# A change to a kernel

A Trainium2 kernel in raw Bass. Each change is traced through the code before it is run; then its result is given, and at the end why.

## The inputs

From the reference program:

~~~python
D_MODEL = 2048
BATCH = 1
SEQ = 512
DEPTH = 1
DEC_BATCH = 8
DEC_SEQ = 8
PAST_LEN = 4096
PAGE_SIZE = 128
N_META = 16
MIX_WIDTH = D_MODEL
GDN_HEAD_DIM = 128
GDN_HEADS = (MIX_WIDTH // 2) // GDN_HEAD_DIM
GDN_KEY_W = GDN_HEADS * GDN_HEAD_DIM
GDN_VAL_W = GDN_HEADS * GDN_HEAD_DIM
HG_HEAD_DIM = 128
HG_EXPAND = 128
HG_HEADS = (MIX_WIDTH - GDN_VAL_W) // HG_HEAD_DIM
HG_KEY_W = HG_HEADS * HG_EXPAND
HG_VAL_W = HG_HEADS * HG_HEAD_DIM
CONV_W = 4
CHUNK = 64
D_FF = 4 * D_MODEL
EPS = 1e-6
SPLIT_SIZES = (GDN_KEY_W, GDN_KEY_W, GDN_VAL_W, GDN_VAL_W, GDN_HEADS, GDN_HEADS,
               HG_KEY_W, HG_KEY_W, HG_VAL_W, HG_VAL_W)
N_IN = 2 * GDN_KEY_W + 2 * GDN_VAL_W + 2 * GDN_HEADS + 2 * HG_KEY_W + 2 * HG_VAL_W
kernel_name = "hymba_gdn_hgrn2_decoder_step"
_drawn_inputs = setup_inputs
def setup_inputs(seed: int = 0) -> dict:
    key = jax.random.key(seed)
    ks = jax.random.split(key, 20)
    f32 = jnp.float32
    nrm = lambda k, shape, s: jax.random.normal(k, shape, f32) * s
    dt = jnp.exp(jax.random.uniform(ks[9], (DEPTH, GDN_HEADS), f32)
                 * (math.log(0.1) - math.log(0.001)) + math.log(0.001))
    return {
        "x_prompt": nrm(ks[0], (BATCH, SEQ, D_MODEL), 1.0),
        "x_sample": nrm(ks[1], (DEC_BATCH, DEC_SEQ, D_MODEL), 1.0),
        "state_gdn_conv": nrm(ks[2], (DEPTH, DEC_BATCH, CONV_W - 1, 3 * GDN_KEY_W), 1.0),
        "state_gdn": nrm(ks[3], (DEPTH, DEC_BATCH, GDN_HEADS, GDN_HEAD_DIM, GDN_HEAD_DIM), 0.1),
        "state_hgrn": nrm(ks[4], (DEPTH, DEC_BATCH, HG_HEADS, HG_EXPAND, HG_HEAD_DIM), 0.5),
        "meta_tokens": nrm(ks[5], (N_META, D_MODEL), 1.0),
        "norm1_w": 1.0 + nrm(ks[6], (DEPTH, D_MODEL), 0.02),
        "w_in": nrm(ks[7], (DEPTH, D_MODEL, N_IN), D_MODEL ** -0.5),
        "conv_w": nrm(ks[8], (DEPTH, CONV_W, 3 * GDN_KEY_W), 0.5),
        "a_log": jnp.log(jax.random.uniform(ks[10], (DEPTH, GDN_HEADS), f32, 1.0, 16.0)),
        "dt_bias": dt + jnp.log(-jnp.expm1(-dt)),
        "gdn_norm_w": 1.0 + nrm(ks[11], (DEPTH, GDN_HEAD_DIM), 0.02),
        "hgrn_lb": nrm(ks[12], (DEPTH, HG_KEY_W), 0.1),
        "hgrn_norm_w": 1.0 + nrm(ks[13], (DEPTH, HG_HEAD_DIM), 0.02),
        "w_out": nrm(ks[14], (DEPTH, MIX_WIDTH, D_MODEL), MIX_WIDTH ** -0.5),
        "norm2_w": 1.0 + nrm(ks[15], (DEPTH, D_MODEL), 0.02),
        "w_up": nrm(ks[16], (DEPTH, D_MODEL, D_FF), D_MODEL ** -0.5),
        "w_down": nrm(ks[17], (DEPTH, D_FF, D_MODEL), D_FF ** -0.5),
        "final_norm_w": 1.0 + nrm(ks[18], (D_MODEL,), 0.02),
    }
def setup_inputs(seed=0):
    import zlib
    import numpy as np
    out = dict(_drawn_inputs(seed))
    spreads = {}
    factors = {'gdn_norm_w': 6.81, 'hgrn_norm_w': 6.804, 'norm2_w': 3.26, 'final_norm_w': 2.834}
    for name, (base, spread) in spreads.items():
        noise = np.random.default_rng([zlib.crc32(name.encode()), seed]).standard_normal(out[name].shape)
        drawn = base * np.exp(spread * noise) if base else spread * noise
        out[name] = __import__('jax').numpy.asarray(drawn.astype(out[name].dtype))
    for name, factor in factors.items():
        out[name] = (out[name] * factor).astype(out[name].dtype)
    return out
~~~

## The kernel

This version passes the check below. Parts that the changes do not touch are left out, as marked.

~~~python
from contextlib import ExitStack
import concourse.bass as bass
from concourse import mybir
F32 = mybir.dt.float32
F32R = mybir.dt.float32r
U8 = mybir.dt.uint8
ALU = mybir.AluOpType
ACT = mybir.ActivationFunctionType
AX = mybir.AxisListType
P = 128
D = 2048
KT = D // P
SB, ST = 8, 8
NS, NM, NP_ = SB * ST, 16, 512
T0 = NS + NM
N = T0 + NP_
HALF = N // 2
NW = 5
# ... lines 19 to 29 left out
UK = 8
# ... lines 31 to 33 left out
LEVELS = [1, 2, 4, 8, 16, 32, 64]
# ... lines 35 to 39 left out
CHUNKS = UP_PAIRS // KP
PAIRS = UP_PAIRS + CHUNKS * KP
BLOCKS = 6
IN_UNITS = 2 + 16 * HEADS
OUT_U0 = IN_UNITS
OUT_T0 = 1 + 8 * HEADS
MLP_U0 = OUT_U0 + 2 * KT
K_ORDER = list(range(KT))
MIX_GROUPS = [(0, 4), (4, 7), (8, 12), (12, 15)]
UB = [0, 1, 2, 4, 5, 6, 7]
BLOCK_AT = [2, 3, 0, 1, 4, 5]
LATE_SPLITS = {"l2": (8,), "l4": (9,), "l8": (10,), "l16": (11,), "l32": (12,), "l64": (13,), "o": (14,), "out": (15,)}
SPLITS_HI = {"gates": (7,), **LATE_SPLITS}
SPLITS_LO = {"gates_b": (7,), **LATE_SPLITS}
EARLY = 8
EARLY_HI = {"turn_v": 0, "diag": 1, "l2": 2, "l8": 3, "l32": 4, "l64": 5}
EARLY_LO = {"turn_k": 0, "diag": 1, "l2": 2, "l8": 3, "l32": 4, "l64": 5}
FILL_TO = {"gates": 7, "turn_v": 11, "turn_k": 16, "diag": 20, "l1": 24, "l2": 29, "l4": 34, "l8": 39, "l16": 45, "l32": 51,
           "l64": 56, "o": 60, "out": 64, "st0": 71}
OUT_STEPS = ([(0, k) for k in range(KP - 1)] + [(1, k) for k in range(4)] + [(0, KP - 1)] + [(1, k) for k in range(4, KP)]
             + [(q, k) for q in range(2, EARLY) for k in range(KP)]
             + [(q, k) for q in range(EARLY, 2 * EARLY) for k in range(KP, KT)]
             + [(q, k) for q in range(2 * EARLY, EARLY + KT) for k in range(KT)])
PART_AT = [(0, 288), (11520, 288), (576, 288), (1152, 288), (10592, 288), (12200, 288), (12776, 288), (11168, 2184)]
F_ORDER = ([f"{i}_{k}" for k in range(KP - 1) for i in range(3)]
           + ["0_7", "1_7", "3a", "3b", "2_7", "4", "5a", "5b", "6"])
VEC_ROWS = 3 * KT + HEADS + 2
def unit_of(p, i):
    return MLP_U0 + FORMS * p + i
def form_no(name):
    return F_ORDER.index(name) + 1
def ev_no(p, n):
    return 6 * p + n if p < UP_PAIRS else 6 * UP_PAIRS + FORMS * (p - UP_PAIRS) + n
def ev_end(p):
    return ev_no(p, 6 if p < UP_PAIRS else FORMS)
def last_unit(q):
    return q if q < 2 * EARLY else 2 * (q - EARLY) + 1
def unit_order(h, i):
    return {13: 14, 14: 13}.get(i, i) if h == HEADS - 1 else i
def out_done(q):
    return OUT_U0 + last_unit(q) + 1
STEPS = PAIRS - UP_PAIRS
FIRST_FORMS = len(F_ORDER) + FORMS
def window(p):
    return [(p - UP_PAIRS + i) % UP_PAIRS for i in range(KP)]
def block_loads(n):
    p = n // 4
    return 2 if p >= UP_PAIRS and p - UP_PAIRS + KP > UP_PAIRS else 1
def block_count(n):
    return 16 * sum(block_loads(m) for m in range(n % BLOCKS, n + 1, BLOCKS))
def step_forms(t, group):
    return FIRST_FORMS + 2 * (t - 1) + 1 + group
def w0(c):
    return 0 if c == 0 else T0 + P * (c - 1)
def wn(c):
    return T0 if c == 0 else P
MASK_STEPS = 5 + 2 + 4 + 5 + 4 + 1 + len(LEVELS) * (3 + NW) + NW
def settle(eng, spare, steps, name, h):
    i = steps.names.index(name)
    if i or not isinstance(h, int) or h:
        eng.wait_ge(steps.sem, h * steps.n + i)
    steps.done(eng.tensor_tensor(spare[:, 0:1], spare[:, 1:2], spare[:, 1:2], ALU.add), name)
class Steps:
    def __init__(self, sem, names):
        self.sem, self.names, self.n = sem, list(names), len(names)
        self.next = 0
        assert len(set(self.names)) == self.n
    def done(self, ins, name):
        assert self.names[self.next % self.n] == name, (self.names[self.next % self.n], name)
        self.next += 1
        ins.then_inc(self.sem, 1)
    def wait(self, eng, name, h):
        eng.wait_ge(self.sem, h * self.n + (self.names.index(name) + 1))
def spread(stages, first, last):
    n = len(stages)
    return {s: first + (i * (last - first)) // max(n - 1, 1) for i, s in enumerate(stages)}
INV = [b for b in LEVELS if b > 1]
T_STEPS = [f"{s}{b}" for b in INV[:-1] for s in ("p", "tp", "t")]
GDN_STAGES = {"gates": 0, "conv_out": 4, "norms": 15, "rows": 16, "scores": 20, "turn_v": 21, "turn_k": 22, "ws0": 23,
              "turn_r0": 24,
# ... lines 120 to 127 stand in the diff
             "one_lb", "dt", "clamp", "abs", "soft", "g", "b", "e_arg", "cols"]
GDN_PE = (["conv_in", "conv_out", "norms", "scores", "turn_v", "turn_k", "ws0", "turn_r0", "t1"] + T_STEPS
          + ["p64", "tp64", "vn0", "o0", "st0"] + [f"{s}_{c}" for c in range(1, NW) for s in ("ws", "vn", "st", "o")]
          + ["stb", "out"])
GDN_ACT = (["exp", "ln", "sig", "conv_out", "zexp", "zln", "zsig", "decay", "square", "eb", "rln", "rexp", "vt", "r0", "t1"] + [f"{s}{b}" for b in INV[:-1] for s in ("p", "t")] + ["p64", "vn0"]
           + [f"{s}_{c}" for c in range(1, NW) for s in ("vn", "o")] + ["osq", "oln", "oexp"])
GDN_DVE = (["conv_in", "conv_0", "conv_1", "conv_2", "last", "diff", "clamp", "zclamp", "qkv", "zs", "dm", "vb", "kn",
            "kb", "qn", "keb", "qe", "at", "qkd", "tt0", "tt1", "kd", "o0s", "r0"] + ["t2", "t4", "t8", "sb_scale", "t16", "t32"]
# ... lines 136 to 148 stand in the diff
    with ctx:
        def sb(name, shape, dt=F32, stack=ctx):
            return stack.enter_context(nc.sbuf_tensor(name, shape, dt))
        def sem(name):
            return ctx.enter_context(nc.semaphore(name))
        xT_dram = nc.dram_tensor("xT_scratch", [D, N], F32, kind="Internal").ap().rearrange("(k p) n -> p k n", p=P)
        mix_dram = nc.dram_tensor("mix_scratch", [D, N], F32, kind="Internal").ap().rearrange("(k p) n -> p k n", p=P)
        rows_dram = nc.dram_tensor("rows_scratch", [2, HEADS, N], F32, kind="Internal").ap()
        u_dram = nc.dram_tensor("u_forms", [UP_PAIRS, FORMS + 1, P, TH], F32, kind="Internal").ap()
        x1_dram = nc.dram_tensor("x1_scratch", [KP, P, 4, TH], F32, kind="Internal").ap()
        with ExitStack() as s:
            y = sb("y", [P, NW, D], stack=s)
        with ExitStack() as s:
            forms_b = sb("forms_b", [P, 4, 2, KP, TH], F32R, stack=s)
        h_hi = sb("h_hi", [P, KT, N], F32R)
        h_lo = sb("h_lo", [P, KT, N], F32R)
        w_raw = sb("w_raw", [P, RAW, UK, P])
        w_hi = sb("w_hi", [P, 2, UK, P], F32R)
        w_lo = sb("w_lo", [P, 2, UK, P], F32R)
        ident = sb("ident", [P, P])
        ones = sb("ones", [P, P])
        vecs = sb("vecs_t", [P, VEC_ROWS])
        norm2_w, lb_raw = vecs[:, KT:2 * KT], vecs[:, 2 * KT:2 * KT + HEADS]
        gdn_w, hg_w = (vecs[:, 2 * KT + HEADS + i:2 * KT + HEADS + i + 1] for i in range(2))
        final_w = vecs[:, 2 * KT + HEADS + 2:VEC_ROWS]
        eps = sb("eps", [P, 1])
        pool_spare, dve_spare = sb("pool_spare", [1, 4]), sb("dve_spare", [1, 2])
        rstd = sb("rstd", [P, N])
        with ExitStack() as s:
            x_tok = sb("x_tok", [P, NW, D], stack=s)
            xT = sb("xT", [P, KT, N], stack=s)
            conv_rows = sb("conv_rows", [TAPS * 3 * HEADS, P], stack=s)
            vec_rows = sb("vec_rows", [VEC_ROWS, P], stack=s)
            ssq = sb("ssq", [P, NW, 4], stack=s)
            ssum = sb("ssum", [P, NW], stack=s)
        diag = x_tok[:, 0, 0:NW * P].rearrange("p (a b) -> p a b", a=NW)
        with ExitStack() as s:
            part_mem = sb("part_mem", [P, 15536], stack=s)
        with ExitStack() as s:
            tmp = sb("tmp", [P, 12200], stack=s)
            u = sb("u", [P, 3, UW], stack=s)
            gz = sb("gz", [P, N], stack=s)
            hq, hf, hv, hz, ho = (sb(n, [P, N], stack=s) for n in ("hq", "hf", "hv", "hz", "ho"))
            last = sb("last", [P, (SB + 1) * PRE, 3], stack=s)
            hist_out = sb("hist_out", [3 * (SB + 1) * PRE, P], stack=s)
            state = sb("state", [P, SB, P], stack=s)
            hstate = sb("hstate", [P, SB, P], stack=s)
            beta_rows = sb("beta_rows", [16, N], stack=s)
            b_rows = sb("b_rows", [16, N], stack=s)
            b_col = sb("b_col", [P, NW, 16], stack=s)
            e_col = sb("e_col", [P, NW, 16], stack=s)
            lb = sb("lb", [P, HEADS], stack=s)
            one_lb = sb("one_lb", [P, HEADS], stack=s)
            lb_tmp = sb("lb_tmp", [P, 2, HEADS], stack=s)
            conv_w = sb("conv_w_t", [P, TAPS, 3, HEADS], stack=s)
            hist_in = sb("hist_in", [3 * SB * PRE, P], stack=s)
            masks = sb("masks", [P, len(LEVELS), P], stack=s)
            pmask = sb("pmask", [P, len(LEVELS), NW * 64], U8, stack=s)
            imask = sb("imask", [P, NW, P], U8, stack=s)
            causal = sb("causal", [P, NW, P], stack=s)
            seq_rows = sb("seq_rows", [P, SB + 1], stack=s)
            run = sb("run", [P, N], stack=s)
            dt_bias = sb("dt_bias_c", [16, 1], stack=s)
            a_exp = sb("a_exp", [16, 1], stack=s)
        top = [0]
        def at(*shape):
            n = 1
            for d in shape:
                n *= d
            v = tmp[:, top[0]:top[0] + n]
            top[0] += n
            assert top[0] <= 12200
            return v if len(shape) == 1 else v.rearrange("p (a b) -> p a b", a=shape[0])
        conv = at(3, CW)
        gate = at(3, CW)
        qkv = at(3, N)
        rs = at(2, N)
        aT, qkd, xl, tm, tT = (at(NW, P) for _ in range(5))
        pc = at(NW, 64)
        vbt = at(4, P)
        kdt = at(NW, P)
# ... lines 230 to 235 left out
        eb, qe = (conv_f[:, i * N:i * N + N] for i in range(1, 3))
        qe_keb = tmp[:, 2 * N:2 * N + 2 * 3 * CW].rearrange("p (a n) -> p a n", a=2)
        kb, vb, keb = (gate_f[:, i * N:i * N + N] for i in range(3))
        vx = gate_f[:, 0:(SB + 1) * P].rearrange("p (a b) -> p a b", a=SB + 1)
        beta_row, b_row = (t.rearrange("p a b -> p (a b)")[:, 0:N] for t in (kdt, tT))
# ... lines 241 to 290 left out
        mx = ctx.enter_context(nc.psum_tensor("mx", [P, 4, 512], F32))
# ... lines 292 to 369 left out
        hpe, hact, hdve = (Steps(sem("hg_pe"), HG_PE), Steps(sem("hg_act"), HG_ACT), Steps(sem("hg_dve"), HG_DVE))
# ... lines 371 to 373 left out
        dset = Steps(sem("dve_settled"), ["diag"] + [f"l{b}" for b in LEVELS])
# ... lines 375 to 384 left out
        def _(sp):
# ... lines 386 to 400 left out
            def head(h):
                for i in range(16):
                    j = unit_order(h, i)
                    col = (0 if j < 8 else HG0) + (j % 8) // 2 * GK
                    k0 = UK * (j % 2)
                    src = (w_in[:, k0:k0 + UK, col + h * P:col + h * P + P] if isinstance(h, int)
                           else w_in[:, k0:k0 + UK, bass.ds(h * P + col, P)])
# ... lines 408 to 411 left out
            def out_load(v):
                m, k0 = (v % EARLY, UK * (v // EARLY)) if v < 2 * EARLY else (v // 2, UK * (v % 2))
                load(w_out[:, k0:k0 + UK, m * P:m * P + P], OUT_U0 + v, (OUT_U0 + v) % RAW)
# ... lines 415 to 419 left out
            def mix_load(i):
                k0, k1 = MIX_GROUPS[i]
                sp.dma_start(raw[:, k0:k1, 0:NS], mix_dram[:, k0:k1, 0:NS]).then_inc(s_mixin[i], 16)
                sp.dma_start(raw[:, k0:k1, NS:TN], mix_dram[:, k0:k1, T0:N]).then_inc(s_mixin[i], 16)
# ... lines 424 to 455 left out
            for i, (k0, k1) in enumerate(((4, 5), (5, KP))):
                for j in range(2):
                    rows = slice(2 * k0 + j, 2 * k1 + j - 1, 2)
                    sp.dma_start(x1_half(j, 0)[:, k0:k1, 0:NS], xT_dram[:, rows, 0:NS]).then_inc(s_xT[i], 16)
                    sp.dma_start(x1_half(j, 0)[:, k0:k1, NS:TH], xT_dram[:, rows, T0:NM + TH]).then_inc(s_xT[i], 16)
                    sp.dma_start(x1_half(j, 1)[:, k0:k1, :], xT_dram[:, rows, NM + TH:N]).then_inc(s_xT[i], 16)
# ... lines 462 to 525 left out
        def _(pool):
# ... lines 527 to 577 left out
            for i, b in enumerate(LEVELS):
# ... lines 579 to 604 left out
            def hist_load(h):
                gpe.wait(pool, "conv_in", h)
# ... lines 607 to 619 left out
            def gdn_side(h, first):
# ... lines 621 to 625 left out
                for b in INV:
# ... lines 627 to 631 left out
                    i = LEVELS.index(b)
# ... lines 633 to 637 left out
                gdve.wait(pool, f"sc_{NW - 1}", h)
# ... lines 639 to 645 left out
            def hg_side(h):
# ... lines 647 to 652 left out
                hdve.wait(pool, f"sc_{NW - 1}", h)
                settle(pool, pool_spare[:, 2:4], hset, "sc", h)
                pool.dma_start(state1_of("hgrn_prompt", h), hsc[:, NW - 1, :]).then_inc(s_hsc_out, 16)
                hdve.wait(pool, "y", h)
# ... lines 657 to 659 left out
                hdve.wait(pool, "sb", h)
# ... lines 661 to 728 left out
        def bank(i, a, n, rows=P):
# ... lines 730 to 737 left out
        def _(pe):
# ... lines 739 to 787 left out
            cdve.wait(pe, "diag", 0)
            cdve.wait(pe, "x15", 0)
            mm(bank(0, 0, T0), ones[:, :], diag[:, 0, 0:T0], start=True, stop=True)
            for c in range(1, NW):
                ins = mm(bank(0, w0(c), P) if c < 4 else bank(1, 0, P), ones[:, :], diag[:, c, :], start=True, stop=True)
# ... lines 793 to 812 left out
            def gdn(stage, h, first):
                W = lambda steps, name: steps.wait(pe, name, h)
                if stage == "gates":
                    pass
                elif stage == "conv_out":
                    W(gdve, "last")
                    if not first:
                        hdve.wait(pe, "sb", h - 1)
                    gpe.done(pe.transpose(bank(0, 0, P, 3 * (SB + 1) * PRE), last[:, :, :].rearrange("p q j -> p (q j)"),
                                          ident[:, :]), "conv_out")
                elif stage == "norms":
                    W(gact, "square")
                    W(gact, "conv_out")
                    if not first:
                        hact.wait(pe, "oln", h - 1)
# ... lines 828 to 838 left out
                elif stage == "turn_v":
                    W(gdve, "at")
                    gpe.done(turns(0, lambda c: win(vb, c), range(1, NW)), "turn_v")
                elif stage == "turn_k":
                    W(gdve, "qkd")
                    gpe.done(turns(2, lambda c: win(qkv[:, 1, :], c), range(NW)), "turn_k")
                elif stage == "ws0":
                    W(gdve, "qe")
# ... lines 847 to 855 left out
                elif stage == "t1":
                    W(gdve, "kd")
                    W(gdve, "tt1")
                    gpe.done(turns(2, lambda c: tT[:, c, :], range(NW)), "t1")
                elif stage[0] == "p" and stage != "p64":
                    b = int(stage[1:])
                    gpool.wait(pe, f"x{b}", h)
                    if b == 2:
                        W(gact, "t1")
                        W(gact, "vt")
# ... lines 866 to 872 left out
                elif stage[:2] == "tp" and stage != "tp64":
                    b = int(stage[2:])
                    W(gact, f"p{b}")
                    W(gact, "t1" if b == 2 else f"t{b // 2}")
                    W(gact, "r0")
                    for c in t_levels(b):
                        ins = mm(bank(1, 64 * c, 64), tT[:, c, :], pc[:, c, :], start=True, stop=True)
                    gpe.done(ins, stage)
                elif stage[0] == "t" and stage[1:].isdigit():
                    b = int(stage[1:])
                    W(gdve, f"t{b}")
                    if b > 2:
                        W(gact, f"t{b // 2}")
                    gpe.done(turns(2, lambda c: tm[:, c, :], t_levels(b)), stage)
                elif stage == "p64":
                    gpool.wait(pe, "x64", h)
                    W(gdve, "t32")
                    W(gact, "p32")
                    for c in range(1, NW):
                        ins = mm(bank(0, 64 * c, 64), xl[:, c, :], tm[:, c, 0:64], start=True, stop=True)
                    gpe.done(ins, "p64")
                elif stage == "tp64":
                    W(gact, "p64")
                    W(gact, "t32")
                    for c in range(1, NW):
                        ins = mm(bank(1, 64 * c, 64, 64), pc[:, c, :], tT[:, c, 64:P], start=True, stop=True)
                    gpe.done(ins, "tp64")
                elif stage == "vn0":
                    W(gact, "t32")
                    W(gdve, "tt64")
                    gpe.done(mm(bank(1, 384, P), tT[:, 0, :], r, start=True, stop=True), "vn0")
                elif stage == "st0":
                    W(gact, "vn0")
                    gpe.done(mm(bank(3, 0, T0), vn, qkd[:, 0, 0:T0], start=True, stop=True), "o0")
                    W(gdve, "vx0")
                    gpe.done(mm(bank(2, 0, P), kdt[:, 0, :], vx[:, SB, :], start=True, stop=True), "st0")
                elif stage == "stb":
                    W(gdve, "vx")
                    W(gdve, "sc_4")
                    W(gact, "vn_4")
                    for i in range(2):
                        ins = mm(bank(i, 0, 512), kdt[:, 0, :], vx[:, 4 * i:4 * i + 4, :], start=True, stop=True)
                    gpe.done(ins, "stb")
                elif stage[:2] == "ws":
                    c = int(stage[3:])
                    W(gdve, f"sc_{c - 1}")
                    gpe.done(mm(bank(0, P * (c - 1), P), win(keb, c), sc[:, (c - 1) % 2, :], start=True, stop=True), stage)
                elif stage[:2] == "vn":
                    c = int(stage[3:])
                    W(gdve, f"r_{c}")
                    gpe.done(mm(bank(1, P * (c - 1), P), tT[:, c, :], r, start=True, stop=True), stage)
                elif stage[:3] == "st_":
                    c = int(stage[3:])
                    W(gact, f"vn_{c}")
                    gpe.done(mm(bank(2, P * (c - 1), P), kdt[:, c, :], vn, start=True, stop=True), stage)
                    if c == 1:
                        W(gdve, "o0")
                    mm(bank(3, P * (c - 1), P), sc[:, (c - 1) % 2, :], win(qe, c), start=True, stop=False)
                    gpe.done(mm(bank(3, P * (c - 1), P), vn, qkd[:, c, :], start=False, stop=True), f"o_{c}")
                else:
                    assert stage == "out"
                    W(gact, "osq")
                    W(gdve, "sb")
                    gpe.done(token_sums(0, rs[:, 0, :]), "out")
            def hg(stage, h, next_first):
                W = lambda steps, name: steps.wait(pe, name, h)
                if stage == "conv_in":
                    if next_first is not None:
                        conv_in(next_first, False)
                elif stage in ("gates", "gates_b"):
                    pass
                elif stage == "turn_v":
                    gact.wait(pe, "oln", h)
                    hpe.done(turns(0, lambda c: win(hv, c), range(NW)), "turn_v")
                elif stage == "turn_k":
                    W(hdve, "kd")
                    if next_first is not None:
                        gdve.wait(pe, "conv_in", next_first)
                    hpe.done(turns(2, lambda c: win(hkd, c), range(NW)), "turn_k")
                elif stage == "stw":
# ... lines 953 to 963 stand in the diff
                elif stage[0] == "l":
# ... lines 965 to 978 stand in the diff
                        mm(bank(2, ST * b, ST), hstate[:, b, :], hqe[:, ST * b:ST * b + ST], start=b == 0,
                           stop=False, skip_group_check=True)
                    ins = mm(bank(2, 0, T0), hvt[:, 0, :], ha[:, 0, 0:T0], start=False, stop=True, skip_group_check=True)
                    hpe.done(ins, "o0")
                    for c in range(1, NW):
                        mm(bank(3, P * (c - 1), P), hvt[:, c, :], ha[:, c, :], start=True, stop=False)
                        ins = mm(bank(3, P * (c - 1), P), hsc[:, c - 1, :], win(hqe, c), start=False, stop=True)
                    hpe.done(ins, "o")
                elif stage == "st0":
                    for i in range(2):
                        ins = mm(bank(i, 0, 512), hkdt[:, 0, :], hvx[:, 4 * i:4 * i + 4, :], start=True, stop=True)
                    hpe.done(ins, "st0")
                else:
                    assert stage == "out"
                    W(hact, "osq")
                    hpe.done(token_sums(2, h_arg), "out")
            def conv_in(h, first):
                pe.wait_ge(s_hist, h * 16 + 16)
                if not first:
                    gdve.wait(pe, "sc_4", h - 1)
                n_ = 3 * SB * PRE
                gpe.done(pe.transpose(bank(2, 0, n_), hist_in[:, :], ident[0:n_, 0:n_]), "conv_in")
            def mixer_at(stages, run_stage, j):
                def after(k):
                    for st, pos in stages.items():
                        if pos == UK * j + k:
                            run_stage(st)
                return after
            def head(h, first):
                for j in range(16):
                    if j < 8:
                        def run_stage(st):
                            if not first:
                                hg(st, h - 1, h)
                            elif st == "conv_in":
                                conv_in(0, True)
                            elif st == "l1":
                                small_cols()
                        after = mixer_at(HG_STAGES, run_stage, j)
                    else:
                        after = mixer_at(GDN_STAGES, lambda st: gdn(st, h, first), j - 8)
                    t = unit_order(h, j)
                    unit(h * 16 + (2 + j), j % 2, 1 + t // 2, h * 8 + (1 + t // 2), UK * (t % 2), t % 2 == 0, t % 2 == 1,
                         after=after)
            head(0, True)
            for h in range(1, HEADS):
                head(h, False)
            def out_step(q, v, k, first, last_, unit_end):
                if q in (0, EARLY):
                    pe.wait_ge(s_k_lo, KT + K_ORDER.index(k) + 1)
                u_ = OUT_U0 + v
                ins = ktile(outs(q), u_ % 2, k % UK, k, first, last_, TH)
                if unit_end:
                    ins.then_inc(s_unit, 1)
            def out_tile(q, k):
                v = q if q < 2 * EARLY else 2 * (q - EARLY) + k // UK
                if k % UK == 0:
                    pe.wait_ge(s_lo, OUT_U0 + v + 1)
                k0, k1 = (0, KP) if q < EARLY else (KP, KT) if q < 2 * EARLY else (0, KT)
                if k == k0:
                    pe.wait_ge(s_evac, OUT_T0 + q - 1)
                out_step(q, v, k, k == k0, k == k1 - 1, k % UK == UK - 1)
            early = iter(OUT_STEPS)
            filled = 0
            for st in HG_STAGES:
                hg(st, HEADS - 1, None)
                while filled < FILL_TO.get(st, 0):
                    out_tile(*next(early))
                    filled += 1
            for q, k in early:
                out_tile(q, k)
            def part_product(p, i, ks):
                f_hi, f_lo = form(i)
                u_ = unit_of(p, i)
                out = pbank(p, "abacaba"[i])
                t = p - UP_PAIRS
                for k in ks:
                    if t > 0 and k == KP - 1 and i in (0, 3):
                        pe.wait_ge(s_flo, step_forms(t, i // 3))
                    if p == 0 and i < 3:
# ... lines 1059 to 1133 left out
        def _(act):
# ... lines 1135 to 1174 left out
            def small():
# ... lines 1176 to 1182 left out
                cdve.wait(act, "clamp", 0)
# ... lines 1184 to 1192 left out
            def gdn(stage, h, first):
                W = lambda steps, name: steps.wait(act, name, h)
                done = gact.done
                if stage == "gates":
                    W(gdve, "conv_2")
                    if not first:
                        hdve.wait(act, "y", h - 1)
                    done(A(gate, conv, ACT.Exp, scale=-1.0), "exp")
                    W(gdve, "clamp")
# ... lines 1202 to 1210 left out
                    W(gdve, "zclamp")
# ... lines 1212 to 1225 left out
                elif stage == "turn_v":
                    W(gpe, "turn_v")
                    done(A(vbt, wins(0, 4), ACT.Copy), "vt")
# ... lines 1229 to 1252 left out
                elif stage[:3] == "st_":
# ... lines 1254 to 1256 left out
                    if c == NW - 1:
                        W(gact, f"o_{c}")
                        W(gdve, "o0")
# ... lines 1260 to 1268 left out
            def decays(b, h):
                hdve.wait(act, f"arg{b}", h)
                v = level(h_arg, b)[:, :, 1, :] if b == 1 else h_arg[:, (0 if b < 8 else NS if b == 8 else T0):N]
                hact.done(A(v, v, ACT.Exp), f"e{b}")
            def hg(stage, h):
                W = lambda steps, name: steps.wait(act, name, h)
                done = hact.done
                if stage == "gates":
# ... lines 1277 to 1281 left out
                    W(hdve, "clamp")
                    done(A(hl, hf[:, :], ACT.Ln, bias=1.0), "ln")
                    done(A(hkd, hf[:, :], ACT.Ln, bias=1.0, scale=pick(lb, h)), "lnlb")
                    W(hact, "ln")
                    done(A(heb, hl, ACT.Exp, scale=-1.0), "sig")
                    W(hdve, "zclamp")
                    done(A(ho[:, :], ho[:, :], ACT.Ln, bias=1.0), "zln")
                    W(hact, "zln")
                    done(A(ho[:, :], ho[:, :], ACT.Exp, scale=-1.0), "zsig")
                elif stage == "gates_b":
                    W(hdve, "b")
                    W(hdve, "k")
                    done(A(heb, hb, ACT.Exp), "eb")
                    W(hdve, "kdarg")
                    done(A(hkd, hkd, ACT.Exp), "kdexp")
                elif stage == "turn_v":
                    W(hpe, "turn_v")
                    done(A(hvt, wins(0), ACT.Copy), "vt")
                    decays(1, h)
                elif stage == "turn_k":
                    decays(2, h)
                elif stage[0] == "l":
                    b = int(stage[1:])
                    if 1 < b < LEVELS[-1]:
                        decays(2 * b, h)
                elif stage == "o":
                    W(hpe, "o0")
                    done(A(ho[:, 0:T0], bank(2, 0, T0), ACT.Copy), "o0")
# ... lines 1310 to 1313 left out
                    W(hact, "o")
                    done(A(h_arg, ho[:, :], ACT.Square), "osq")
                elif stage == "out":
                    W(hpe, "out")
                    done(A(halves(hl), sums(2), ACT.Ln, bias=eps[:, :], scale=1.0 / P), "oln")
                    W(hact, "oln")
                    done(A(hl, hl, ACT.Exp, scale=-0.5), "oexp")
            def split_hi(n):
                k = K_ORDER[n]
                if k in (7, 15):
                    src = go if k == 7 else ho
                    (gdve if k == 7 else hdve).wait(act, "y", HEADS - 1)
                    A(h_hi[:, k, 0:NS], src[:, 0:NS], ACT.Copy)
                    A(h_hi[:, k, NS:TN], src[:, T0:N], ACT.Copy).then_inc(s_k_hi, 1)
                else:
                    g = [i for i, (k0, k1) in enumerate(MIX_GROUPS) if k0 <= k < k1][0]
                    act.wait_ge(s_mixin[g], 32)
                    A(h_hi[:, k, 0:TN], h_lo[:, k, 0:TN].bitcast(F32), ACT.Copy).then_inc(s_k_hi, 1)
            def head(h, first):
                for j in range(16):
                    hi_at(h, 16, 3 + j)
                    if j < 8:
                        for st, pos in HG_STAGES.items():
# ... lines 1337 to 1354 left out
            for st in HG_STAGES:
# ... lines 1356 to 1552 left out
        def _(dve):
# ... lines 1554 to 1585 left out
            cdve.done(TT(diag[:, :, :], ident[:, :].unsqueeze(1).to_broadcast([P, NW, P]),
                         ssum[:, :].unsqueeze(2).to_broadcast([P, NW, P]), ALU.mult), "diag")
# ... lines 1588 to 1612 left out
            def small_rest():
                cact.wait(dve, "b_exp", 0)
                cdve.done(TS(bag1, bag1, BIG, None, ALU.min), "clamp")
# ... lines 1616 to 1639 left out
            def convolve(j, h):
                o = conv[:, j, :]
                for t in range(TAPS):
# ... lines 1643 to 1647 left out
                    if t == 0:
                        dve.wait_ge(s_evac, h * 8 + (2 + j))
                        gdve.wait(dve, "conv_in", h)
# ... lines 1651 to 1658 left out
            def gdn(stage, h, first):
                W = lambda steps, name: steps.wait(dve, name, h)
                done = gdve.done
                if stage == "gates":
# ... lines 1663 to 1670 left out
                    done(TS(gate, gate, BIG, None, ALU.min), "clamp")
                    W(gact, "zexp")
                    done(TS(gze, gze, BIG, None, ALU.min), "zclamp")
# ... lines 1674 to 1679 left out
                    done(TT(gz[:, :], gz[:, :], gze, ALU.mult), "zs")
# ... lines 1681 to 1690 left out
                elif stage == "rows":
# ... lines 1692 to 1695 left out
                    done(TT(qe, qkv[:, 0, :], eb, ALU.mult), "qe")
# ... lines 1697 to 1705 left out
                elif stage == "turn_k":
                    W(gpe, "turn_k")
                    e = e_col[:, :, h + HEADS:h + HEADS + 1] if isinstance(h, int) else e_col[:, :, bass.ds(h + HEADS, 1)]
                    done(TT(kdt, wins(2), e.to_broadcast([P, NW, P]), ALU.mult), "kd")
# ... lines 1710 to 1714 left out
                elif stage[:2] == "tp" and stage != "tp64":
# ... lines 1716 to 1721 left out
                    if b == 8:
                        W(gpe, "ws0")
                        last_ = seq(eb)[:, :, ST - 1:ST].to_broadcast([P, SB, P])
                        done(TT(state[:, :, :], state[:, :, :], last_, ALU.mult), "sb_scale")
# ... lines 1726 to 1729 left out
                elif stage == "vn0":
                    W(gact, "vn0")
                    W(gpe, "scores")
                    done(TS(vx[:, SB, :], vn, seq_rows[:, SB:SB + 1], None, ALU.mult), "vx0")
                    done(TT(vx[:, 0:SB, :], vn.unsqueeze(1).to_broadcast([P, SB, P]),
                            seq_rows[:, 0:SB].unsqueeze(2).to_broadcast([P, SB, P]), ALU.mult), "vx")
                elif stage == "st0":
                    W(gpe, "st0")
                    if not first:
                        dve.wait_ge(s_gsc_out, h * 16)
                    done(dve.tensor_copy(sc[:, 0, :], bank(2, 0, P)), "sc_0")
                    dve.tensor_copy(go[:, NS:T0], bank(3, NS, NM))
                    done(TT(go[:, 0:NS], go[:, 0:NS], bank(3, 0, NS), ALU.add), "o0")
                elif stage == "stb":
                    W(gpe, "stb")
                    W(gdve, "sb_scale")
# ... lines 1746 to 1750 left out
                elif stage[:3] == "st_":
                    c = int(stage[3:])
                    W(gpe, f"o_{c}")
                    W(gdve, f"sc_{c - 1}")
                    end = w0(c) + P - 1
                    done(STT(sc[:, c % 2, :], sc[:, (c - 1) % 2, :], eb[:, end:end + 1], bank(2, P * (c - 1), P),
                             ALU.mult, ALU.add), f"sc_{c}")
                elif stage == "out":
                    W(gact, "oexp")
                    done(STT(go, go, gdn_w, rs[:, 1, :], ALU.mult, ALU.mult), "y1")
                    W(gdve, "y1")
                    W(gdve, "zs")
                    done(TT(go, go, gz[:, :], ALU.mult), "y")
            def level_arg(i, h):
                b = LEVELS[i]
                if i:
                    hdve.wait(dve, "q1" if i == 1 else f"kk{LEVELS[i - 1]}", h)
# ... lines 1768 to 1771 left out
                hdve.done(TT(o[:, :, 1, :], v[:, :, 1, :], ref, ALU.subtract), f"arg{b}")
            def level_ops(i, h):
                b = LEVELS[i]
                o = level(h_arg, b)
                hact.wait(dve, f"e{b}", h)
                if i:
                    hpe.wait(dve, f"l{LEVELS[i - 1]}", h)
                hdve.done(TT(compact(hqq, b), level(hq, b)[:, :, 1, :], o[:, :, 1, :], ALU.mult), f"q{b}")
                if i:
                    hdve.done(TT(level(hkk, b)[:, :, 0, :], level(hk, b)[:, :, 0, :], o[:, :, 0, :], ALU.mult), f"kk{b}")
                if i + 1 < len(LEVELS):
                    level_arg(i + 1, h)
            def take_level(i, h):
                b = LEVELS[i]
                W = lambda steps, name: steps.wait(dve, name, h)
                W(hpe, f"l{b}")
                W(hdve, f"a{LEVELS[i - 1]}" if i else "diag")
                settle(dve, dve_spare, dset, f"l{b}", h)
                if b == 64:
                    hdve.done(dve.tensor_copy(ha[0:64, 1:, 64:P], wins(i % 2, NW, 64)[0:64, 1:, :]), "a64")
# ... lines 1792 to 1800 left out
                hdve.done(dve.copy_predicated(right, msk, dat), f"a{b}")
            def hg(stage, h, nxt):
                W = lambda steps, name: steps.wait(dve, name, h)
                done = hdve.done
                if stage == "conv_in":
                    if nxt is not None:
                        history(nxt)
                elif stage == "gates":
                    W(hact, "exp")
                    done(TS(hf[:, :], hf[:, :], BIG, None, ALU.min), "clamp")
                    W(hact, "zexp")
                    done(TS(ho[:, :], ho[:, :], BIG, None, ALU.min), "zclamp")
                    W(hact, "lnlb")
                    W(hact, "sig")
                    done(TT(hl, hkd, hl, ALU.subtract), "g")
                    W(hdve, "g")
                    done(scan(hb, hl), "b")
                    done(TS(hk, hf[:, :], pick(one_lb, h), None, ALU.mult), "k0")
                    W(hdve, "k0")
                    done(TT(hk, hk, heb, ALU.mult), "k")
                elif stage == "gates_b":
                    W(hdve, "b")
                    done(end_arg(hkd, hb), "kdarg")
                    W(hact, "kdexp")
                    W(hdve, "k")
                    done(TT(hkd, hkd, hk, ALU.mult), "kd")
                    level_arg(0, h)
                elif stage == "turn_v":
                    W(hact, "vt")
# ... lines 1830 to 1833 left out
                    done(TT(hvx, hvt[:, 0:1, :].to_broadcast([P, SB + 1, P]),
                            seq_rows[:, :].unsqueeze(2).to_broadcast([P, SB + 1, P]), ALU.mult), "vx")
                elif stage == "turn_k":
                    W(hpe, "turn_k")
                    done(dve.tensor_copy(hkdt, wins(2)), "kdt")
                    level_ops(0, h)
                elif stage == "stw":
                    W(hpe, "stw")
                    done(dve.tensor_copy(hsc[:, 0, :], bank(0, 0, P)), "sc_0")
                    for c in range(1, NW):
                        W(hdve, f"sc_{c - 1}")
                        end = w0(c) + P - 1
                        done(STT(hsc[:, c, :], hsc[:, c - 1, :], heb[:, end:end + 1], mxf[:, P * c:P * c + P],
                                 ALU.mult, ALU.add), f"sc_{c}")
                elif stage == "diag":
                    W(hpe, "diag")
                    hpool.wait(dve, "zero", h)
                    settle(dve, dve_spare, dset, "diag", h)
                    done(dve.copy_predicated(ha, imask[:, :, :], wins(2)), "diag")
                    W(hact, "eb")
                    done(TT(hqe, hq[:, :], heb, ALU.mult), "qe")
                    W(hact, "zsig")
                    done(TT(hz[:, :], hz[:, :], ho[:, :], ALU.mult), "zs")
                elif stage[0] == "l":
                    i = LEVELS.index(int(stage[1:]))
# ... lines 1859 to 1861 left out
                    if i == len(LEVELS) - 1:
                        take_level(i, h)
                elif stage == "st0":
                    W(hpe, "o")
                    last_ = seq(heb)[:, :, ST - 1:ST]
                    done(TT(hstate[:, :, :], hstate[:, :, :], last_.to_broadcast([P, SB, P]), ALU.mult), "sb_scale")
                    W(hpe, "st0")
                    W(hdve, "sb_scale")
                    done(TT(hstate[:, :, :], hstate[:, :, :], wins(0, SB), ALU.add), "sb")
                elif stage == "out":
                    W(hact, "oexp")
                    done(STT(ho[:, :], ho[:, :], hg_w, hl, ALU.mult, ALU.mult), "y1")
                    W(hdve, "y1")
                    W(hdve, "zs")
                    done(TT(ho[:, :], ho[:, :], hz[:, :], ALU.mult), "y")
            def history(h):
                gpe.wait(dve, "conv_in", h)
                gdve.done(dve.tensor_copy(u[:, :, 0:UP0].rearrange("p j (b t) -> p j b t", b=SB)[:, :, :, 0:PRE],
                                          bank(2, 0, 3 * SB * PRE).rearrange("p (b q j) -> p j b q", b=SB, j=3)), "conv_in")
# ... lines 1881 to 1898 left out
            def head(h, first):
                for j in range(16):
# ... lines 1901 to 1910 left out
                    if j < 8:
                        for st, pos in HG_STAGES.items():
                            if pos // UK == j:
# ... lines 1914 to 1917 left out
                                elif st == "conv_in":
# ... lines 1919 to 1966 left out
            for st in HG_STAGES:
# ... lines 1968 to 2212 left out
~~~

## The check

Each version is built for the chip and then run in the instruction-level simulator with its race detector on. The run must end, and the outputs must be finite and agree with the reference within bounds. A version can fail by a data race, a semaphore race, a deadlock, NaN or inf, wrong values, a read of memory that it has not written, or a refusal by the build. The simulator fills memory that was never written with NaN and refuses most reads of bytes that still belong to an earlier tile. The race detector takes semaphore waits and drains, with what follows from them, as order. Queue order serves between TensorE's matmuls and transposes, except in the row-tile case below; on another engine it does not order a compute instruction's write after an earlier compute instruction's read, whatever the distance. It also counts as data races, when nothing orders them, two engines on one PSUM bank and 32-partition quadrant, reads included; two matmuls from different row tiles of one tiling mode into one bank and quadrant; and two Pool instructions in which different Q7 cores both read or both write the same 16 partitions, the cores being counted from each operand's start partition. A wait on an engine's compute instruction covers its earlier compute instructions. Most reads of SBUF or PSUM bytes last written under another tensor's name are refused, padding included.

## Change 1, to the kernel above

~~~diff
--- before.py
+++ after.py
@@ -120,8 +120,8 @@
               **spread(["t1"] + T_STEPS + ["p64", "tp64", "vn0", "st0"]
                        + [f"{s}_{c}" for c in range(1, NW) for s in ("ws", "vn", "st")], 25, 57),
               "stb": 58, "out": 61}
-HG_STAGES = {"gates": 0, "conv_in": 5, "gates_b": 8, "turn_v": 10, "turn_k": 18, "stw": 20, "diag": 22,
-             **spread([f"l{b}" for b in LEVELS] + ["o", "out", "st0"], 24, 58)}
+HG_STAGES = {"gates": 0, "conv_in": 5, "gates_b": 8, "turn_v": 10, "turn_k": 18, "diag": 20,
+             **spread([f"l{b}" for b in LEVELS] + ["stw", "o", "out", "st0"], 22, 58)}
 START_PE = ["conv_rows", "vec_rows"] + [f"turn{k}" for k in range(KT)] + ["rstd", "cols"]
 START_ACT = ["ln", "exp", "a", "lb", "b_exp", "b_ln", "b_sig", "s_exp", "s_ln", "e_exp"]
 START_DVE = ["params", "ssq0"] + [f"x{k}" for k in range(KT)] + ["ssum", "diag", "rstd", "lb0", "lb1", "lb2", "lb3",
@@ -136,13 +136,12 @@
            + ["tt64", "vx0", "vx", "sc_0", "o0"] + [f"{s}_{c}" for c in range(1, NW) for s in ("r", "sc")]
            + ["sb", "y1", "y"])
 GDN_POOL = [f"x{b}" for b in INV]
-HG_PE = ["turn_v", "turn_k", "stw", "diag"] + [f"l{b}" for b in LEVELS] + ["o0", "o", "out", "st0"]
+HG_PE = ["turn_v", "turn_k", "diag"] + [f"l{b}" for b in LEVELS] + ["stw", "o0", "o", "out", "st0"]
 HG_ACT = (["exp", "zexp", "ln", "lnlb", "sig", "zln", "zsig", "eb", "kdexp", "vt"] + [f"e{b}" for b in LEVELS]
           + ["o0", "o", "osq", "oln", "oexp"])
 LEVEL_DVE = [s for i, b in enumerate(LEVELS[1:]) for s in ([f"a{LEVELS[i]}", f"q{b}", f"kk{b}"] + ([f"arg{2 * b}"] if b < 64 else []))]
-HG_DVE = (["clamp", "zclamp", "g", "b", "k0", "k", "kdarg", "kd", "arg1", "vx", "kdt", "q1", "arg2", "sc_0"]
-          + [f"sc_{c}" for c in range(1, NW)] + ["diag", "qe", "zs"] + LEVEL_DVE + ["a64"]
-          + ["y1", "y", "sb_scale", "sb"])
+HG_DVE = (["clamp", "zclamp", "g", "b", "k0", "k", "kdarg", "kd", "arg1", "vx", "kdt", "q1", "arg2", "diag", "qe", "zs"]
+          + LEVEL_DVE + ["a64"] + [f"sc_{c}" for c in range(NW)] + ["y1", "y", "sb_scale", "sb"])
 HG_POOL = ["zero"]
 def hymba_kernel(nc, io):
     ctx = ExitStack()
@@ -953,11 +952,13 @@
                     W(hdve, "kdt")
                     W(hdve, "vx")
                     W(hact, "vt")
+                    W(hdve, "a64")
                     mm(bank(0, 0, P), hkdt[:, 0, :], hvx[:, SB, :], start=True, stop=True)
                     for c in range(1, NW):
                         ins = mm(mxf[:, P * c:P * c + P], hkdt[:, c, :], hvt[:, c, :], start=True, stop=True)
                     hpe.done(ins, "stw")
                 elif stage == "diag":
+                    W(hdve, "kdt")
                     for c in range(NW):
                         ins = mm(mxf[:, 1024 + P * c:1024 + P * c + P], win(hk, c), win(hq, c), start=True, stop=True)
                     hpe.done(ins, "diag")
@@ -965,14 +966,17 @@
                     b = int(stage[1:])
                     i = LEVELS.index(b)
                     W(hdve, f"kk{b}" if i else "q1")
-                    W(hdve, "sc_4" if i < 2 else f"a{LEVELS[i - 2]}")
+                    if i < 2:
+                        W(hact, "vt")
+                    else:
+                        W(hdve, f"a{LEVELS[i - 2]}")
                     n_ = 64 if b == 64 else P
                     for c in t_levels(b):
                         left = win(hkk if i else hk, c, n_)
                         ins = mm(bank(i % 2, 64 * c, 64, n_), left, hqq[:, ctok(c):ctok(c) + 64], start=True, stop=True)
                     hpe.done(ins, stage)
                 elif stage == "o":
-                    W(hdve, "a64")
+                    W(hdve, "sc_4")
                     W(hact, "eb")
                     pe.wait_ge(s_hst, h * 16 + 16)
                     for b in range(SB):
~~~

### Trace

1. The diff by hunk.
 - HG_STAGES: "stw" moves from position 20 to after "l64"; "diag" goes from 22 to 20; the spread covers 10 names from 22 to 58.
 - HG_PE: "stw" goes after l64 and before "o0". HG_DVE: sc_0..sc_4 go from before "diag" to after "a64".
 - PE "stw": gains `W(hdve, "a64")`; writes mx banks 0 and 1, reads hkdt, hvx, hvt.
 - PE "diag": gains `W(hdve, "kdt")`; writes banks 2 and 3.
 - PE levels: for i < 2 the wait on sc_4 becomes `W(hact, "vt")`; writes banks 0 and 1.
 - PE "o": a64 becomes sc_4.

2. Stage positions. The list is l1,l2,l4,l8,l16,l32,l64,stw,o,out,st0, so n = 11 and span 36: 22, 25, 29, 32, 36, 40, 43, 47, 50, 54, 58. All lie below 64. Dict order is emission order in `for st in HG_STAGES`. It ends gates, conv_in, ..., diag, l1..l64, stw, o, out, st0. The `assert self.names[...] == name` in `Steps.done` must hold on each engine.

3. PE order: turn_v, turn_k, diag, l1..l64, stw, o0, o, out, st0. This matches HG_PE. conv_in posts to gpe, not hpe.

4. DVE order. "gates" gives clamp, zclamp, g, b, k0, k; gates_b gives kdarg, kd, arg1; turn_v gives vx; turn_k gives kdt, then level_ops(0): q1, arg2. Then diag: diag, qe, zs. Levels follow, whose lines 1859-1861 are left out; LEVEL_DVE gives a1,q2,kk2,arg4,... and then `take_level(i, h)` posts a64 on the last level. Then stw: sc_0..sc_4, all in the loop c = 1..4. Then out: y1, y; st0: sb_scale, sb. In HG_STAGES "out" precedes "st0", and HG_DVE has y1, y, sb_scale, sb. The order matches.

5. Does a DVE settle step break? dset names are diag, l1..l64; order unchanged. ACT has no stw branch in the printed hg, so HG_ACT order is unchanged.

6. FILL_TO lacks "stw" both before and after: `FILL_TO.get(st, 0)` gives 0. The tail loop therefore fills nothing after stw. EARLY_HI and SPLITS keys name stages other than stw, so no key is missing.

7. Deadlock at the levels. PE l1 waits q1, vt and kdt indirectly. DVE take_level(0) waits hpe l1 and hdve diag; level 2 on PE waits kk2, whose DVE predecessor is a1 in LEVEL_DVE order, which waits l1. No cycle. PE stw waits a64; a64 waits hpe l64, issued earlier on PE. DVE sc_0 waits stw. PE o waits sc_4, which DVE posts in stage stw before anything needing o. ACT "o" waits o0. No cycle.

8. PSUM bank 0/1 at l1. Is bank 0 free when l1 writes? Its prior content there is turn_v, `turns(0, lambda c: win(hv, c), range(NW))`, banks 0 and 1, five blocks of 128. Readers: ACT `A(hvt, wins(0), ACT.Copy)`, "vt". Level 1 now waits vt, closing that. l2 writes `bank(1, ...)`, and NW = 5 blocks of 128 spill turn_v into bank 1; PE's earlier wait at l1 covers it too. In the passing version sc_4 implied stw's vt wait; vt replaces it.

9. Bank 2/3 at "diag". turn_k writes banks 2 and 3, read by DVE `tensor_copy(hkdt, wins(2))`, kdt. Diag now waits kdt. Previously the kdt wait in stw preceded it. That closes. The diag inputs hk and hq: hk's "k" precedes kdt on DVE, and hq's gating by the unit evacuation is unseen but the same.

10. Bank of levels against stw. l64 uses i = 6, bank(0, 64c, 64): c to 4 reaches column 320, bank 0. l32 uses bank 1. Read of l64: take_level(6), `wins(i % 2, NW, 64)`, a64. Stw waits a64, which covers a32 as well. So banks 0 and 1 are free at stw.

11. Bank 0/1 after stw. `bank(0, 0, P)` and `mxf[:, P*c...]` for c = 1..4 place c = 4 at column 512, bank 1. DVE sc_0..sc_4 read them. "st0" then writes banks 0 and 1 with no wait of its own; PE "o" waits sc_4 earlier, so it is ordered. In "o", banks 2 and 3 are written: their earlier reader is DVE diag's `copy_predicated(ha, ..., wins(2))`, earlier than a64 and sc_4. Closed.

12. SBUF: are hkdt, hvx, hvt alive until late stw? hvt and hkdt are already read by "o" and "st0" matmuls, and hvx by st0, `hvx[:, 4*i:4*i+4, :]`. But stw also reads `hvx[:, SB, :]`, slice 8, which st0 does not read. hsc is written later: could hsc, hvx or hkdt share bytes with hkk, hqq, h_arg or ha? The definitions lie in lines 230-290, left out. Since st0 reads hvx 0..7 and hkdt block 0 last, only slice 8 and hkdt blocks 1..4 have newly longer lives.

13. hkdt blocks 1..4: stw reads `hkdt[:, c, :]`. If hkdt were reused by another tile between stw and l64, a WAR would arise. In the old code, levels wrote hqq, hkk, h_arg and ha after kdt. Notably, q1 and arg2 are written by DVE immediately after kdt and before the old stw had any ordering: `level_ops(0, h)` has no wait on hpe stw. So hqq and h_arg are disjoint from hkdt and hvx. hkk is first written at kk2, by level_ops(1) after `hpe.wait(dve, "l1")`, after the old stw. ha is zeroed by Pool "zero", whose gate in hg_side is left out (647-652).

14. Pool's zero. Line 647-652 may hold waits on hpe stages, such as one for ha. `hpool.wait(dve, "zero", h)` precedes diag on DVE. If the zero waited on "stw" in hidden lines, DVE diag would wait zero, zero wait stw, stw wait a64: a cycle. The same lines could instead wait on an earlier name. Nothing printed settles this; the diff leaves it untouched.

15. The other hsc consumers. Pool waits `hdve.wait(pool, f"sc_{NW - 1}", h)`, settles hset "sc", and DMAs hsc[:, 4, :], then waits y. With sc_4 later but before y, the order holds. The settle and DMA now run later. On DVE the sc_4 write of the next head against this head's DMA read: that write must be ordered after s_hsc_out; printed "stw" has no such wait, and the hidden one may sit at 1830-1833 (turn_v, earlier on DVE). The next head's stw is still later than this head's DMA, so distance grows with respect to that wait. Since turn_v of the next head follows, a wait there still covers sc_4's DMA.

16. heb at sc: `heb[:, end:end + 1]` comes from ACT "eb". Formerly stw on DVE came before diag's `W(hact, "eb")`, with the kdexp wait covering it (kdexp follows eb). Now diag's wait covers it as well. Does anything overwrite heb before the new sc? st0 still reads `seq(heb)`, but only tokens 0..63, while sc reads ends 207 to 591. ACT's `A(h_arg, ...)` writes h_arg, not heb; hqe is written from heb at diag. The alias cannot be told from the printed lines.

17. hsc reuse against GDN. Level stages and hsc: old hsc lived from stw to "o", across the levels; now it is written later. A shorter life cannot add overlap on that side. The hg stages occupy w units 0-7 with gdn in 8-15, and position 58 still ends before.

18. Cross-head: gdn work of next head begins after hg st0 on PE. `conv_in` waits sc_4 of gdn, a gdve name, not altered. "conv_in" transposes into bank 2 at position 5, and hpe turn_k waits gdve conv_in; unchanged.

19. Weighing. The step order and bank hand-overs close on printed lines: vt, kdt, a64, sc_4. The riskiest new access is stw's late read of hkdt blocks 1..4, and of hvx slice 8, after the levels write hkk; part of it closes by step 13, and its remainder rests on unprinted views, as does Pool's zero. The riskiest bank write, stw into banks 0 and 1, closes on `W(hdve, "a64")`. The forecast is a pass.

Verdict before the run: it passes the check (chance of passing: 73 in 100).

### Result

The version passed the check. It also gave the right result on a Trainium2 chip.

## Why change 1 passed

A near version failed with a data race:

~~~text
PsumBankConflict: PSUM bank conflict (core 0): DVE READ(mx) and the earlier PE WRITE(mx) both use PSUM bank 6, partitions 0-31, and nothing orders them: the earlier instruction is PE instruction #1245 and engine DVE is only synchronized with PE instructions through #1229.
Prior Instruction I-3441 :  PE Matmult out=[dt.float32@mx_set+1408:[[2048, 128], [1, 128]]] in=[dt.float32@hq_set+336:[[592, 128], [1, 128]], dt.float32@tmp_set+3368:[[12200, 128], [1, 128]]] start_tensor_calc=True stop_tensor_calc=True tile_size=(128, 128) tile_position=(0, 0) 
[cut]
~~~

From that version to this one:

~~~diff
--- before.py
+++ after.py
@@ -959,4 +959,5 @@
                     hpe.done(ins, "stw")
                 elif stage == "diag":
+                    W(hdve, "kdt")
                     for c in range(NW):
                         ins = mm(mxf[:, 1024 + P * c:1024 + P * c + P], win(hk, c), win(hq, c), start=True, stop=True)
~~~

The easiest place to break was PSUM handover around `turn_k`. PE writes turned `hkd` with `turns(2, ...)` into `mx` banks 2 and 3. DVE empties it with `dve.tensor_copy(hkdt, wins(2))`, posted as "kdt". PE "diag" then writes from column 1024 of `mxf`, the same two banks.

In the passing kernel "stw" stood before "diag" on PE, and its `W(hdve, "kdt")` held both. The change moves "stw" behind l64, so that wait no longer precedes "diag". The added `W(hdve, "kdt")` in "diag" replaces it.

The near version lacks only that line. Its message names a PE write at `mx_set+1408`: 1024 + 3·128, with `hq_set+336` = `w0(3)`, so the c = 3 matmul of "diag". Column 1408 lies in the tensor's bank 2, reported as PSUM bank 6. The DVE instruction is cut; it is likely the "kdt" copy, which has waited only for `turn_k`. DVE is synchronised with PE through #1229 and the write is #1245.

The deciding rule, from the check and the PSUM page: two engines on one bank and quadrant need an order, reads included. The skill page says such a collision is a hardware error with wrong data; the near version on a chip is not run.

The delayed "stw" also reuses banks 0 and 1, and its `W(hdve, "a64")` orders it after the level reads.

The trace in hindsight. The forecast was right. Step 9 decided it: it names the `turn_k` result in banks 2 and 3, the "kdt" read, the lost order through "stw" and the new wait.

Step 1 is false: "the spread covers 10 names"; the new list has 7 levels plus 4, so 11, as step 2 counts. Step 4 is false in a detail: "sc_0..sc_4, all in the loop c = 1..4"; "sc_0" is posted by the `tensor_copy` before that loop, and the order it concludes still holds. Step 18 is false: "gdn work of next head begins after hg st0 on PE"; `conv_in` for the next head runs at position 5, before "st0" at 58.

Steps 12 to 16 rested partly on left-out lines. The pass settles for this run that Pool's "zero" closes no cycle and that no checked alias breaks the late reads of `hkdt` and `hvx`.

To carry over. When a stage is moved later on a queue, list the waits it supplied to the stages that followed it, and check that each stage left ahead still waits for the last reader of the PSUM banks it overwrites.
